# A change to a kernel

A Trainium2 kernel in Tile. Each change is traced through the code before it is run; then its result is given, and at the end why.

## The inputs

From the reference program:

~~~python
D_MODEL = 1024
BATCH = 1
SEQ = 1024
DEPTH = 2
GRID_W = 64
CTX_LEN = 256
EPS = 1e-6
LRU_WIDTH = D_MODEL
LRU_HEADS = 8
LRU_HEAD_DIM = LRU_WIDTH // LRU_HEADS
LRU_C = 8.0
CONV_W = 4
CONV_LEFT = 2
FNET_WIDTH = D_MODEL
FNET_GROUPS = 4
FNET_GROUP_DIM = FNET_WIDTH // FNET_GROUPS
EVEN_IN = 2 * (LRU_WIDTH + FNET_WIDTH)
EVEN_MIX = LRU_WIDTH + FNET_WIDTH
RET_HEADS = 4
RET_QK_DIM = D_MODEL // RET_HEADS
RET_V_DIM = 2 * D_MODEL // RET_HEADS
RET_QK = RET_HEADS * RET_QK_DIM
RET_MIX = RET_HEADS * RET_V_DIM
ODD_IN = 2 * RET_QK + 2 * RET_MIX
CHUNK = 128
ROPE_THETA = 10000.0
ROPE_FREQS = RET_QK_DIM // 4
kernel_name = 'hybrid_rglru_fourier_retention_prefix_trunk'
_drawn_inputs = setup_inputs
def setup_inputs(seed: int = 0):
    key = jax.random.key(seed)
    ks = jax.random.split(key, 21)
    n_even = (DEPTH + 1) // 2
    n_odd = DEPTH // 2
    f32 = jnp.float32
    def nrm(k, shape, scale):
        return scale * jax.random.normal(k, shape, f32)
    u = jax.random.uniform(ks[16], (n_even, 2, LRU_WIDTH), f32, 0.9, 0.999)
    a = u ** (1.0 / LRU_C)
    base_lg = jnp.log1p(-jnp.exp2(-5.0 - jnp.arange(RET_HEADS, dtype=f32)))
    return {
        'x': nrm(ks[0], (BATCH, SEQ, D_MODEL), 1.0),
        'c': nrm(ks[1], (BATCH, D_MODEL), 1.0),
        'ctx': nrm(ks[2], (BATCH, CTX_LEN, D_MODEL), 1.0),
        'c_ctx': nrm(ks[3], (D_MODEL,), 1.0),
        'mod_w': nrm(ks[4], (DEPTH, D_MODEL, 3 * D_MODEL), D_MODEL ** -0.5),
        'mod_b': nrm(ks[5], (DEPTH, 3 * D_MODEL), 0.01),
        'pre_g': 1.0 + nrm(ks[6], (DEPTH, D_MODEL), 0.02),
        'post_g': 1.0 + nrm(ks[7], (DEPTH, D_MODEL), 0.02),
        'mix_w_in': nrm(ks[8], (n_even, D_MODEL, EVEN_IN), D_MODEL ** -0.5),
        'mix_w_out': nrm(ks[9], (n_even, EVEN_MIX, D_MODEL), EVEN_MIX ** -0.5),
        'conv_w': nrm(ks[10], (n_even, CONV_W, LRU_WIDTH), CONV_W ** -0.5),
        'conv_b': nrm(ks[11], (n_even, LRU_WIDTH), 0.01),
        'lru_wa': nrm(ks[12], (n_even, 2, LRU_HEADS, LRU_HEAD_DIM, LRU_HEAD_DIM), LRU_HEAD_DIM ** -0.5),
        'lru_ba': nrm(ks[13], (n_even, 2, LRU_WIDTH), 0.01),
        'lru_wx': nrm(ks[14], (n_even, 2, LRU_HEADS, LRU_HEAD_DIM, LRU_HEAD_DIM), LRU_HEAD_DIM ** -0.5),
        'lru_bx': nrm(ks[15], (n_even, 2, LRU_WIDTH), 0.01),
        'lru_lam': jnp.log(a) - jnp.log1p(-a),
        'fnet_w': nrm(ks[17], (n_even, FNET_GROUPS, FNET_GROUP_DIM, FNET_GROUP_DIM), FNET_GROUP_DIM ** -0.5),
        'ret_w_in': nrm(ks[18], (n_odd, D_MODEL, ODD_IN), D_MODEL ** -0.5),
        'ret_w_out': nrm(ks[19], (n_odd, RET_MIX, D_MODEL), RET_MIX ** -0.5),
        'ret_log_gamma': base_lg * jnp.exp(nrm(ks[20], (n_odd, 2, RET_HEADS), 0.05)),
    }
def setup_inputs(seed=0):
    import zlib
    import numpy as np
    out = dict(_drawn_inputs(seed))
    spreads = {}
    factors = {'post_g': 2.754, 'conv_b': 4.414, 'lru_ba': 30.412, 'lru_bx': 8.0}
    for name, (base, spread) in spreads.items():
        noise = np.random.default_rng([zlib.crc32(name.encode()), seed]).standard_normal(out[name].shape)
        drawn = base * np.exp(spread * noise) if base else spread * noise
        out[name] = jnp.asarray(drawn.astype(out[name].dtype))
    for name, factor in factors.items():
        out[name] = (out[name] * factor).astype(out[name].dtype)
    return out
~~~

## The kernel

This version passes the check below. Parts that the changes do not touch are left out, as marked.

~~~python
from contextlib import ExitStack
import numpy as np
import concourse.bass as bass
import concourse.tile as tile
from concourse import mybir
F32 = mybir.dt.float32
F32R = mybir.dt.float32r
AF = mybir.ActivationFunctionType
ALU = mybir.AluOpType
AX = mybir.AxisListType
PSUM = bass.MemoryType.PSUM
DRAM = bass.MemoryType.DRAM
P = 128
D = 1024
T = 1024
TC = 256
NT = T + TC
KT = D // P
EPS = 1e-6
H = 4
NCH = T // P
CHUNKS = [(0, 256), (256, 512), (768, 512)]
def build(nc, tc, I, out, dbg=None):
    ctx = ExitStack()
    with ctx:
        _build(ctx, nc, tc, I, out, dbg or {})
def _build(ctx, nc, tc, I, out, dbg):
    def mm(o, a, b, start, stop):
        nc.tensor.matmul(o, lhsT=a, rhs=b, start=start, stop=stop)
    def low(o, x, h, eng=None):
        hh = h.bitcast(F32)
        if eng is nc.gpsimd:
            nc.gpsimd.tensor_tensor(out=o, in0=x, in1=hh, op=ALU.subtract)
        else:
            nc.vector.tensor_tensor(out=o, in0=x, in1=hh, op=ALU.subtract)
    def split(x, h, l, he="a", le="v"):
        if he == "a":
            nc.scalar.copy(h, x)
        else:
            nc.vector.tensor_copy(h, x)
        low(l, x, h, nc.gpsimd if le == "g" else None)
    def acc3(o, ah, al, bh, bl, start, stop):
        mm(o, ah, bh, start, False)
        mm(o, ah, bl, False, False)
        mm(o, al, bh, False, stop)
    def pool(name, bufs=1, side=None, space=None):
        kw = dict(name=name, bufs=bufs)
        if side:
            kw["side"] = side
        if space:
            kw["space"] = space
        if space is not DRAM:
            kw["reuse_waits"] = "tile"
        return tc.alloc_tile_pool(**kw)
    dram = pool("dram", space=DRAM)
    yb_d = dram.tile([KT, P, NT], F32, name="yb_d")
    x1_d = dram.tile([KT, P, T], F32, name="x1_d")
    qs_d = dram.tile([H, P, NCH, 384], F32, name="qs_d")
    k_d = dram.tile([H, 10, P, 256], F32, name="k_d")
    v_d = dram.tile([H, 10, P, 512], F32, name="v_d")
    g_d = dram.tile([H, P, NCH, 4, P], F32, name="g_d")
    cp = pool("const")
    ones = cp.tile([P, P], F32, name="ones")
    nc.vector.memset(ones, 1.0)
    eps_t = cp.tile([P, 1], F32, name="eps_t")
    nc.vector.memset(eps_t, EPS)
    ident = cp.tile([P, P], F32, name="ident")
    nc.scalar.dma_start(ident, I["ident"])
    sel = cp.tile([P, 2], F32, name="sel")
    nc.scalar.dma_start(sel, I["sel"])
    modb = cp.tile([P, 2, 24], F32, name="modb")
    nc.scalar.dma_start(modb, I["modb"])
    gcol = cp.tile([P, 2, 2, 8], F32, name="gcol")
    nc.scalar.dma_start(gcol, I["gcol"])
    convw = cp.tile([P, 5, 8], F32, name="convw")
    nc.scalar.dma_start(convw, I["convw"])
    lrub = cp.tile([P, 3, 2, 8], F32, name="lrub")
    nc.scalar.dma_start(lrub, I["lrub"])
    cc = cp.tile([P, 8, 2], F32, name="cc")
    nc.scalar.dma_start(cc, I["cc"])
    s32 = cp.tile([P, 8, 32], F32, name="s32")
    nc.vector.memset(s32, 0.0)
    nc.scalar.activation(s32[:, :, 0:2], cc, AF.Silu)
    gs = cp.tile([P, 2, 8, 2], F32, name="gs")
    sh = cp.tile([P, 2, 8, 2], F32, name="sh")
    gp = cp.tile([P, 2, 8, 2], F32, name="gp")
    sc1 = cp.tile([P, 2, 8], F32, name="sc1")
    nc.vector.tensor_scalar(out=sc1, in0=modb[:, :, 8:16], scalar1=1.0, scalar2=None, op0=ALU.add)
    sp8 = cp.tile([P, 2, 8], F32, name="sp8")
    sn8 = cp.tile([P, 2, 8], F32, name="sn8")
    def softplus():
        t = [cp.tile([P, 2, 8], F32, name=f"spt{i}") for i in range(5)]
        lam = lrub[:, 2]
        nc.vector.tensor_scalar(out=t[0], in0=lam, scalar1=-1.0, scalar2=None, op0=ALU.mult)
        nc.vector.tensor_tensor(out=t[1], in0=t[0], in1=lam, op=ALU.max)
        nc.scalar.activation(t[2], t[1], AF.Exp, scale=-1.0)
        nc.vector.tensor_scalar(out=t[3], in0=t[2], scalar1=2.0, scalar2=None, op0=ALU.add)
        nc.vector.reciprocal(t[1], t[3])
        nc.vector.tensor_tensor(out=t[2], in0=t[2], in1=t[1], op=ALU.mult)
        nc.vector.tensor_tensor(out=t[3], in0=t[2], in1=t[2], op=ALU.mult)
        nc.vector.tensor_scalar(out=t[4], in0=t[3], scalar1=1.0 / 19, scalar2=None, op0=ALU.mult)
        for n in (17, 15, 13, 11, 9, 7, 5, 3):
            nc.vector.scalar_tensor_tensor(out=t[4], in0=t[4], scalar=1.0 / n, in1=t[3], op0=ALU.add, op1=ALU.mult)
        nc.vector.scalar_tensor_tensor(out=t[4], in0=t[4], scalar=1.0, in1=t[2], op0=ALU.add, op1=ALU.mult)
        nc.vector.tensor_scalar(out=t[0], in0=t[0], scalar1=0.0, scalar2=None, op0=ALU.max)
        nc.vector.scalar_tensor_tensor(out=t[4], in0=t[4], scalar=2.0, in1=t[0], op0=ALU.mult, op1=ALU.add)
        nc.vector.tensor_scalar(out=sp8, in0=t[4], scalar1=8.0, scalar2=None, op0=ALU.mult)
        nc.vector.tensor_scalar(out=sn8, in0=t[4], scalar1=-8.0, scalar2=None, op0=ALU.mult)
    def mod_piece(pl, psl, src):
        raw = pl.tile([P, 8, 256], F32, tag="modw", name="modw")
        nc.sync.dma_start(raw, src)
        a = psl.tile([P, 512], F32, tag="aux", name="mod_a", bufs=4)
        for k in range(8):
            j = k % 4
            nc.tensor.matmul(a[32 * j:32 * j + 32, 0:256], lhsT=s32[:, k, :], rhs=raw[:, k, :],
                             start=(k < 4), stop=(k >= 4), tile_position=(0, 32 * j))
        r = pl.tile([P, 256], F32, tag="modr", name="modr")
        nc.vector.tensor_copy(r, a[:, 0:256])
        c4 = psl.tile([P, 512], F32, tag="aux", name="mod_c", bufs=4)
        for h in range(2):
            mm(c4[:, 2 * h:2 * h + 2], r[:, h * P:(h + 1) * P], sel, True, True)
        return c4
    def mod_pre(pl, psl, l, f):
        c4 = mod_piece(pl, psl, I["modA"][l, f])
        nc.vector.tensor_scalar(out=sh[:, l, f, :], in0=c4[:, 0:2], scalar1=modb[:, l, f:f + 1], scalar2=None, op0=ALU.add)
        nc.vector.tensor_scalar(out=gs[:, l, f, :], in0=c4[:, 2:4], scalar1=sc1[:, l, f:f + 1],
                                scalar2=gcol[:, 0, l, f:f + 1], op0=ALU.add, op1=ALU.mult)
    def mod_gate(pl, psl, l, i):
        c4 = mod_piece(pl, psl, I["modG"][l, i])
        for h in range(2):
            f = 2 * i + h
            nc.vector.tensor_scalar(out=gp[:, l, f, :], in0=c4[:, 2 * h:2 * h + 2], scalar1=modb[:, l, 16 + f:17 + f],
                                    scalar2=gcol[:, 1, l, f:f + 1], op0=ALU.add, op1=ALU.mult)
    def rstd_into(r, ss):
        nc.scalar.activation(r, ss, AF.Sqrt, bias=eps_t, scale=1.0 / D)
        nc.vector.reciprocal(r, r)
    xp = pool("xop")
    def xtile(k):
        return (xp.tile([P, NT], F32R, tag=f"xh{k}", name=f"xh{k}"), xp.tile([P, NT], F32R, tag=f"xl{k}", name=f"xl{k}"))
    wp = pool("w0", side="right")
    fc = pool("fconst")
    ps = pool("ps0", space=PSUM)
    def wtile(src, off=0):
        raw = wp.tile([P, 8, P], F32, tag="wr", name="wr", bufs=2)
        wh = wp.tile([P, 8, P], F32R, tag="wh", name="wh", bufs=2)
        wl = wp.tile([P, 8, P], F32R, tag="wl", name="wl", bufs=2)
        if off:
            with tc.high_priority(offset=off):
                nc.sync.dma_start(raw, src)
                split(raw, wh, wl)
        else:
            nc.sync.dma_start(raw, src)
            split(raw, wh, wl)
        return wh, wl
    hx = [None] * KT
    sp = pool("start")
    xr = []
    for f in range(KT):
        t = sp.tile([P, NT], F32, tag=f"xr{f}", name=f"xr{f}")
# ... lines 160 to 162 left out
    sst = [ps.tile([P, 512], F32, tag="mm", name="ss", bufs=4) for _ in CHUNKS]
    for f in range(KT):
        for i, (c0, cn) in enumerate(CHUNKS):
            sq = sp.tile([P, 512], F32, tag="sq", name="sq", bufs=3)
            nc.scalar.activation(sq[:, :cn], xr[f][:, c0:c0 + cn], AF.Square)
            mm(sst[i][:, :cn], ones, sq[:, :cn], f == 0, f == KT - 1)
    rs = sp.tile([P, NT], F32, name="rs")
    for i, (c0, cn) in enumerate(CHUNKS):
        rstd_into(rs[:, c0:c0 + cn], sst[i][:, :cn])
    for f in range(KT):
        mod_pre(sp, ps, 0, f)
        hx[f] = xtile(f)
        hh, hl = hx[f]
        for c0, cn in CHUNKS:
# ... lines 177 to 183 left out
    def proj0(n, off):
        wh, wl = wtile(I["win"][n], off)
        for c0, cn in CHUNKS:
            o = ps.tile([P, 512], F32, tag="mm", name="pj", bufs=4)
            for k in range(KT):
                hh, hl = hx[k]
                acc3(o[:, :cn], wh[:, k, :], wl[:, k, :], hh[:, c0:c0 + cn], hl[:, c0:c0 + cn], k == 0, k == KT - 1)
            yield c0, cn, o
    dft = {}
    cts = fc.tile([P, 260], F32, name="cts")
    nc.scalar.dma_start(cts, I["dftx"])
    cd = fc.tile([P, 2, 2, 256], F32, name="cd")
    nc.scalar.dma_start(cd, I["cd"])
    dh = fc.tile([P, 2, 1028], F32R, name="dh")
    dl = fc.tile([P, 2, 1028], F32R, name="dl")
    COSE, COSO, SINE, SINO = (0, 258), (258, 256), (514, 256), (770, 258)
    fp = pool("four")
    for j in range(2):
        for b in range(2):
            s = slice(b * 514, (b + 1) * 514)
            dr = fp.tile([P, 514], F32, tag="fw", name="dr", bufs=1)
            nc.scalar.dma_start(dr, I["dftc"][:, j, s])
            split(dr, dh[:, j, s], dl[:, j, s])
    for g in range(4):
        fw = fp.tile([P, 2, 256], F32, tag="fw", name="fw")
        nc.sync.dma_start(fw, I["fw"][g])
        cw = []
        for m in range(2):
            pc = ps.tile([P, 2, 256], F32, tag="aux", name="cwp", bufs=4)
# ... lines 213 to 215 left out
            f_ = fp.tile([P, 2, 256], F32, tag=f"cwf{m}", name=f"cwf{m}")
            h_ = fp.tile([P, 2, 256], F32R, tag=f"cwh{m}", name=f"cwh{m}")
            l_ = fp.tile([P, 2, 256], F32R, tag=f"cwl{m}", name=f"cwl{m}")
# ... lines 219 to 223 left out
        for ct in range(2):
            z = fp.tile([P, NT + 2], F32, tag="z", name="z", bufs=1)
# ... lines 226 to 230 left out
            s2 = fp.tile([P, 4], F32, tag="zsp", name="zsp", bufs=2)
            zz = []
            for e, op in ((0, ALU.add), (1, ALU.subtract)):
                w = fp.tile([P, 512], F32, tag=f"ze{e}", name=f"ze{e}", bufs=1)
                wc = fp.tile([P, P], F32, tag=f"zc{e}", name=f"zc{e}", bufs=2)
# ... lines 236 to 239 left out
                wh = fp.tile([P, 512], F32R, tag=f"zh{e}", name=f"zh{e}", bufs=2)
                wl = fp.tile([P, 512], F32R, tag=f"zl{e}", name=f"zl{e}", bufs=2)
# ... lines 242 to 247 left out
        A = {}
        Ac = []
        for e in range(2):
            f_, h_, l_ = cw[e]
            for par in range(2):
                pa = ps.tile([P, 2, 256], F32, tag="aux", name="pa", bufs=4)
# ... lines 254 to 258 left out
                ah = fp.tile([P, 2, 256], F32R, tag=f"ah{e}{par}", name="ah")
                al = fp.tile([P, 2, 256], F32R, tag=f"al{e}{par}", name="al")
                split(pa, ah, al)
                A[e, par] = (ah, al)
            pa = ps.tile([P, 2, 256], F32, tag="aux", name="pac", bufs=4)
            for ct in range(2):
                mm(pa[:, 0, :], zf[ct][e][0], f_[:, ct, :], ct == 0, ct == 1)
            a = fp.tile([P, 256], F32, tag=f"ac{e}", name="ac")
            nc.scalar.copy(a, pa[:, 0, :])
            Ac.append(a)
        for ct in range(2):
            cs = slice(ct * P, (ct + 1) * P)
            pn = ps.tile([P, 512], F32, tag="aux", name="pn", bufs=4)
            for k in range(2):
                mm(pn[:, 0:2], cw[0][0][:, k, cs], zsp[k][:, 0:2], k == 0, k == 1)
            nb = fp.tile([P, 4], F32, tag="nb", name="nb", bufs=2)
            nc.vector.tensor_copy(nb[:, 0:2], pn[:, 0:2])
            nc.vector.tensor_scalar(out=nb[:, 2:4], in0=pn[:, 0:2], scalar1=-1.0, scalar2=None, op0=ALU.mult)
            def dftmm(e, par, blk):
                o = ps.tile([P, 512], F32, tag="aux", name="pd", bufs=4)
                b0, bn = blk
                ah, al = A[e, par]
                for j in range(2):
                    acc3(o[:, :bn], ah[:, j, cs], al[:, j, cs], dh[:, j, b0:b0 + bn], dl[:, j, b0:b0 + bn], j == 0, j == 1)
                return o
            pe = dftmm(0, 0, COSE)
            po = dftmm(0, 1, COSO)
            spe = fp.tile([P, 258], F32, tag="spe", name="spe")
            nc.scalar.activation(spe[:, 0:258:2], pe[:, 0:258:2], AF.Identity, bias=nb[:, 0:1], scale=1.0)
            nc.scalar.activation(spe[:, 1:258:2], pe[:, 1:258:2], AF.Identity, bias=nb[:, 2:3], scale=1.0)
            u = fp.tile([P, 256], F32, tag="u", name="u")
# ... lines 290 to 294 left out
            sqe = fp.tile([P, 256], F32, tag="sqe", name="sqe")
            nc.scalar.copy(sqe, qe[:, 0:256])
            v = fp.tile([P, 256], F32, tag="v", name="v")
# ... lines 298 to 300 left out
            y = fp.tile([P, NT], F32, tag="y", name="y", bufs=2)
            L = TC
# ... lines 303 to 308 left out
            pcx = ps.tile([P, 2, 130], F32, tag="aux", name="pcx", bufs=4)
            for e in range(2):
                mm(pcx[:, e, :], Ac[e][:, cs], cts[:, e * 130:(e + 1) * 130], True, True)
            spc = fp.tile([P, 130], F32, tag="spc", name="spc")
# ... lines 313 to 316 left out
            for c0, cn, o in proj0(24 + 2 * g + ct, 120):
                s = fp.tile([P, 512], F32, tag="sgb", name="sgb", bufs=2)[:, :cn]
# ... lines 319 to 325 left out
    yap = pool("ya", side="right")
    lp = pool("lru")
    ya = []
    softplus()
    NZ = NT + 2
    ZCH = [(0, 256), (258, 512), (770, 512)]
    last_sqrt = None
    def after(ins, prev):
        if prev is not None:
            tc.add_manual_dep(ins, prev.name, mybir.DependencyInfo(mybir.DependencyClass.NoSync, mybir.DependencyReason.DATA),
                              reason="table order")
    for n in range(8):
        xa = lp.tile([P, NZ + 4], F32, tag="xa", name="xa", bufs=1)
# ... lines 339 to 341 left out
        for c0, cn, o in proj0(n, 140):
            d0 = c0 + 2 if c0 == 0 else c0 + 4
            nc.scalar.copy(xa[:, d0:d0 + cn], o[:, :cn])
        z = lp.tile([P, NZ], F32, tag="z", name="zl", bufs=1)
        nc.scalar.activation(z, xa[:, 0:NZ], AF.Identity, bias=convw[:, 4, n:n + 1], scale=convw[:, 0, n:n + 1])
# ... lines 347 to 352 left out
        zh = lp.tile([P, NZ], F32R, tag="zh", name="zlh", bufs=1)
        zl = lp.tile([P, NZ], F32R, tag="zl", name="zll", bufs=1)
        split(z, zh, zl, le="g")
        gr = lp.tile([P, 4, P], F32, tag="gr", name="gr", bufs=1)
        gh = lp.tile([P, 4, P], F32R, tag="gh", name="gh", bufs=2)
        gl = lp.tile([P, 4, P], F32R, tag="gl", name="gl", bufs=2)
        with tc.high_priority(offset=100):
            nc.sync.dma_start(gr, I["lruw"][n])
            split(gr, gh, gl)
        yt = yap.tile([P, NT], F32, tag=f"ya{n}", name=f"ya{n}")
        first_sig = []
        prev_y = {}
        steps = []
        for d in range(2):
            order = [0, 1, 2] if d == 0 else [0, 2, 1]
            for ci in order:
                steps.append((d, ci))
        rt, it, tt, at = {}, {}, {}, {}
        lastins = last_sqrt
        sigs = []
        for d, ci in steps:
            z0, cn = ZCH[ci]
            for gi, dst in ((0, rt), (1, it)):
                o = ps.tile([P, 512], F32, tag="aux", name="pg", bufs=4)
                acc3(o[:, :cn], gh[:, 2 * d + gi, :], gl[:, 2 * d + gi, :], zh[:, z0:z0 + cn], zl[:, z0:z0 + cn], True, True)
                t = lp.tile([P, 512], F32, tag=f"g{gi}", name=f"g{gi}", bufs=3)
                ins = nc.scalar.activation(t[:, :cn], o[:, :cn], AF.Sigmoid, bias=lrub[:, gi, d, n:n + 1], scale=1.0)
                sigs.append(ins)
                dst[d, ci] = t
        hprev = {}
        for d, ci in steps:
            z0, cn = ZCH[ci]
            r, i_ = rt[d, ci][:, :cn], it[d, ci][:, :cn]
            t = lp.tile([P, 512], F32, tag="tt", name="tt", bufs=2)[:, :cn]
            nc.scalar.activation(t, r, AF.Tanh, scale=sp8[:, d, n:n + 1])
            nc.scalar.activation(r, r, AF.Exp, scale=sn8[:, d, n:n + 1])
            a2 = lp.tile([P, 512], F32, tag="a2", name="a2", bufs=1)[:, :cn]
            nc.scalar.activation(a2, r, AF.Square)
            nc.vector.scalar_tensor_tensor(out=t, in0=a2, scalar=1.0, in1=t, op0=ALU.add, op1=ALU.mult)
            nc.scalar.activation(t, t, AF.Sqrt)
            nc.vector.tensor_tensor(out=i_, in0=i_, in1=z[:, z0:z0 + cn], op=ALU.mult)
            nc.vector.tensor_tensor(out=t, in0=t, in1=i_, op=ALU.mult)
            y0 = CHUNKS[ci][0]
            if d == 0:
                o = yt[:, y0:y0 + cn]
                init = 0.0 if ci == 0 else yt[:, y0 - 1:y0]
                nc.vector.tensor_tensor_scan(out=o, data0=r, data1=t, initial=init, op0=ALU.mult, op1=ALU.add)
            else:
                hb = lp.tile([P, 512], F32, tag="hb", name="hb", bufs=3)
                init = 0.0 if ci == 0 else hprev["b"]
                nc.vector.tensor_tensor_scan(out=hb[:, 0:cn][:, ::-1], data0=r[:, ::-1], data1=t[:, ::-1], initial=init,
                                             op0=ALU.mult, op1=ALU.add)
                hprev["b"] = hb[:, 0:1]
                hprev[ci] = hb
        for ci in (0, 2, 1):
            y0, cn = CHUNKS[ci]
            nc.vector.tensor_tensor(out=yt[:, y0:y0 + cn], in0=yt[:, y0:y0 + cn], in1=hprev[ci][:, :cn], op=ALU.add)
        for c0, cn, o in proj0(16 + n, 140):
            s = lp.tile([P, 512], F32, tag="sga", name="sga", bufs=2)[:, :cn]
            nc.scalar.activation(s, o[:, :cn], AF.Sigmoid)
            nc.vector.tensor_tensor(out=s, in0=o[:, :cn], in1=s, op=ALU.mult)
            nc.vector.tensor_tensor(out=yt[:, c0:c0 + cn], in0=yt[:, c0:c0 + cn], in1=s, op=ALU.mult)
        ya.append(yt)
        if "ya" in dbg:
            nc.sync.dma_start(dbg["ya"][n], yt)
    lp.release()
    ap_ = pool("acc")
    acc = [ap_.tile([P, NT], F32, tag=f"acc{f}", name=f"acc{f}") for f in range(KT)]
    ep = pool("ep")
    yx = []
    for k in range(KT):
        hh, hl = xtile(k)
        raw = ep.tile([P, NT], F32, tag="ybr", name="ybr", bufs=2)
# ... lines 426 to 428 left out
    def outproj0(f, half, xs):
        wh, wl = wtile(I["wout0"][f, half], 120)
        for c0, cn in CHUNKS:
            o = ps.tile([P, 512], F32, tag="mm", name="po", bufs=4)
            for k in range(KT):
                hh, hl = xs[k]
                acc3(o[:, :cn], wh[:, k, :], wl[:, k, :], hh[:, c0:c0 + cn], hl[:, c0:c0 + cn], k == 0, k == KT - 1)
            yield c0, cn, o
    for f in range(KT):
        for c0, cn, o in outproj0(f, 1, yx):
            nc.scalar.copy(acc[f][:, c0:c0 + cn], o[:, :cn])
    ax = []
    for k in range(KT):
        hh, hl = xtile(k)
        split(ya[k], hh, hl)
        ax.append((hh, hl))
    ssum = ep.tile([P, NT], F32, name="ssum")
    for f in range(KT):
        for c0, cn, o in outproj0(f, 0, ax):
# ... lines 448 to 451 left out
            else:
                sq = ep.tile([P, 512], F32, tag="sq", name="sq", bufs=2)[:, :cn]
# ... lines 454 to 457 left out
    yap.release()
    wp.release()
    mp = pool("modp", side="right")
    for i in range(4):
        mod_gate(mp, ps, 0, i)
    for f in range(KT):
        mod_pre(mp, ps, 1, f)
    for i in range(4):
        mod_gate(mp, ps, 1, i)
    hx = [xtile(f) for f in range(KT)]
    np_ = pool("normp")
    for ci, (c0, cn) in enumerate(CHUNKS):
        s = slice(c0, c0 + cn)
        j = 1 if ci == 0 else 0
        o = ps.tile([P, 512], F32, tag="aux", name="ssb", bufs=4)
        mm(o[:, :cn], ones, ssum[:, s], True, True)
        r = np_.tile([P, 512], F32, tag="rs", name="rs1", bufs=2)[:, :cn]
        rstd_into(r, o[:, :cn])
        o2 = ps.tile([P, 512], F32, tag="aux", name="ssb2", bufs=4)
        for f in range(KT):
            xi = np_.tile([P, 512], F32, tag="xi", name="xi", bufs=2)[:, :cn]
# ... lines 479 to 486 left out
            sq = ep.tile([P, 512], F32, tag="sq", name="sq", bufs=2)[:, :cn]
            nc.scalar.activation(sq, acc[f][:, s], AF.Square)
            mm(o2[:, :cn], ones, sq, f == 0, f == KT - 1)
        r2 = np_.tile([P, 512], F32, tag="rs", name="rs2", bufs=2)[:, :cn]
# ... lines 491 to 498 left out
    mp.release()
# ... lines 500 to 503 left out
    ps = pool("ps1", space=PSUM)
# ... lines 505 to 507 left out
    rope = rp.tile([P, 2, T], F32, name="rope")
    nc.sync.dma_start(rope, I["rope"])
    mskE = rp.tile([P, 4, P], F32, name="mskE")
    nc.sync.dma_start(mskE, I["mskE"])
    lg = lc.tile([P, 8], F32, name="lg")
    nc.sync.dma_start(lg, I["lg"].partition_broadcast(P))
    kx = lc.tile([P, 6], F32, name="kx")
    nc.sync.dma_start(kx, I["kx"])
    qx = lc.tile([P, 2, P], F32, name="qx")
    nc.sync.dma_start(qx, I["qx"])
    qd = lc.tile([P, H, 2, P], F32, name="qd")
    kd = lc.tile([P, H, 6], F32, name="kd")
    cdec = lc.tile([P, 8], F32, name="cdec")
    msk = rp.tile([P, H, P], F32, name="msk")
    for d in range(2):
        for h in range(H):
# ... lines 524 to 527 left out
            t = rp.tile([P, P], F32, tag="mt", name="mt", bufs=2)
# ... lines 529 to 534 left out
    nc.scalar.activation(cdec, lg, AF.Exp, scale=128.0)
    nc.vector.tensor_scalar(out=kd, in0=kd, scalar1=1.0 / 16, scalar2=None, op0=ALU.mult)
    def w1tile(i, off):
        raw = w1.tile([P, 8, 256], F32, tag="wr", name="wr1", bufs=2)
        wh = w1.tile([P, 8, 256], F32R, tag="wh", name="wh1", bufs=2)
        wl = w1.tile([P, 8, 256], F32R, tag="wl", name="wl1", bufs=2)
        with tc.high_priority(offset=off):
            nc.sync.dma_start(raw, I["w1"][i])
            split(raw, wh, wl)
        return wh, wl
    fp = pool("fstage")
    for h in range(H):
        qs = fp.tile([P, NCH, 384], F32, tag="qs", name="qs", bufs=1)
        kt_ = fp.tile([P, 2, T], F32, tag="kt", name="kt", bufs=1)
        for which in range(2):
            wh, wl = w1tile(h * 6 + which, 150)
            for hf in range(2):
                c0 = TC + hf * 512
                pp = []
                for m in range(2):
                    o = ps.tile([P, 512], F32, tag="mm", name="pqk", bufs=4)
# ... lines 556 to 562 left out
                tm = [fp.tile([P, 512], F32, tag=f"rt{i}", name=f"rt{i}", bufs=1) for i in range(4)]
# ... lines 564 to 576 left out
            if which == 1:
                for j in range(2):
                    o = ps.tile([P, 512], F32, tag="v", name="pkc", bufs=2)
# ... lines 580 to 583 left out
                    t = fp.tile([P, 256], F32, tag="ks", name="ks", bufs=3)
                    nc.scalar.copy(t, o[:, 0:256])
                    nc.sync.dma_start(k_d[h, j], t)
        for c in range(NCH):
            cs = slice(c * P, (c + 1) * P)
            o = ps.tile([P, 384], F32, tag="kt", name="pkt", bufs=2)
            for m in range(2):
                nc.tensor.transpose(o[:, m * P:(m + 1) * P], kt_[:, m, cs], ident)
            t = fp.tile([P, 256], F32, tag="ks", name="ks", bufs=3)
# ... lines 593 to 598 left out
        for vh in range(2):
            wh, wl = w1tile(h * 6 + 2 + vh, 150)
            for j in range(10):
                o = ps.tile([P, 512], F32, tag="v", name="pv", bufs=2)
# ... lines 603 to 606 left out
                t = fp.tile([P, 256], F32, tag="vs", name="vs", bufs=3)
                nc.scalar.copy(t, o[:, 0:256])
                nc.sync.dma_start(v_d[h, j, :, vh * 256:(vh + 1) * 256], t)
        for gh_ in range(2):
            wh, wl = w1tile(h * 6 + 4 + gh_, 150)
            for m in range(2):
                for hf in range(2):
                    c0 = TC + hf * 512
                    o = ps.tile([P, 512], F32, tag="mm", name="pgt", bufs=4)
# ... lines 616 to 619 left out
                    t = fp.tile([P, 4, P], F32, tag="gt", name="gt", bufs=3)
# ... lines 621 to 627 left out
    ps = pool("ps2", space=PSUM)
    gp_ = pool("ret")
    hacc = [gp_.tile([P, T], F32, tag=f"ha{f}", name=f"ha{f}") for f in range(KT)]
    def load_kv(h, j):
        kr = gp_.tile([P, 256], F32, tag="kr", name="kr", bufs=3)
        vr = gp_.tile([P, 512], F32, tag="vr", name="vr", bufs=3)
        nc.sync.dma_start(kr, k_d[h, j])
        nc.sync.dma_start(vr, v_d[h, j])
        vh = gp_.tile([P, 512], F32R, tag="vh", name="vh", bufs=3)
        vl = gp_.tile([P, 512], F32R, tag="vl", name="vl", bufs=3)
        split(vr, vh, vl, le="g")
        return kr, vh, vl
    def kdec(kr, col):
        kh = gp_.tile([P, 256], F32R, tag="kh", name="kh", bufs=3)
        kl = gp_.tile([P, 256], F32R, tag="kl", name="kl", bufs=3)
        nc.scalar.activation(kh, kr, AF.Copy, scale=col)
        nc.vector.scalar_tensor_tensor(out=kl, in0=kr, scalar=col, in1=kh.bitcast(F32), op0=ALU.mult, op1=ALU.subtract)
        return kh, kl
    def dstate(ks, vs, m, o, start, stop):
        acc3(o, ks[0][:, m * P:(m + 1) * P], ks[1][:, m * P:(m + 1) * P], vs[0], vs[1], start, stop)
    def outproj1(h, hf, ys):
        for f in range(KT):
            raw = gp_.tile([P, 4, P], F32, tag="wr", name="wr2", bufs=2)
            wh = gp_.tile([P, 4, P], F32R, tag="wh", name="wh2", bufs=2)
            wl = gp_.tile([P, 4, P], F32R, tag="wl", name="wl2", bufs=2)
            nc.sync.dma_start(raw, I["wout1"][h, f])
            split(raw, wh, wl)
            o = ps.tile([P, 512], F32, tag="h", name="ph", bufs=2)
# ... lines 656 to 662 left out
    for h in range(H):
        kv = [load_kv(h, j) for j in range(2)]
        sf = gp_.tile([P, 2, 512], F32, tag="sf", name="sf", bufs=2)
        sb = [None] * NCH
        sb[7] = gp_.tile([P, 2, 512], F32, tag="sb", name="sb", bufs=9)
        for d, dst in ((1, sb[7]), (0, sf)):
            ks = [kdec(kv[j][0], kd[:, h, 2 + 2 * d + j:3 + 2 * d + j]) for j in range(2)]
            for m in range(2):
                o = ps.tile([P, 512], F32, tag="ds", name="pds", bufs=3)
# ... lines 672 to 674 left out
        for c in range(7, 0, -1):
            kr, vh, vl = load_kv(h, 2 + c)
            kb = kdec(kr, kd[:, h, 1:2])
            sb[c - 1] = gp_.tile([P, 2, 512], F32, tag="sb", name="sb", bufs=9)
            for m in range(2):
                o = ps.tile([P, 512], F32, tag="ds", name="pds", bufs=3)
# ... lines 681 to 684 left out
        for c in range(NCH):
            qr = gp_.tile([P, 384], F32, tag="qr", name="qr", bufs=2)
            nc.sync.dma_start(qr, qs_d[h, :, c, :])
            gt = gp_.tile([P, 4, P], F32, tag="gt", name="gt2", bufs=2)
# ... lines 689 to 691 left out
            sch = gp_.tile([P, P], F32R, tag="sch", name="sch", bufs=2)
            scl = gp_.tile([P, P], F32R, tag="scl", name="scl", bufs=2)
            split(qr[:, 256:384], sch, scl)
            o = ps.tile([P, 512], F32, tag="o", name="po", bufs=2)
            acc3(o, sch, scl, vh, vl, True, False)
            for d, st in ((0, sf), (1, sb[c])):
                q = gp_.tile([P, 2, P], F32, tag="qf", name="qf", bufs=2)
                qh = gp_.tile([P, 2, P], F32R, tag="qh", name="qh", bufs=2)
                ql = gp_.tile([P, 2, P], F32R, tag="ql", name="ql", bufs=2)
# ... lines 701 to 703 left out
                for m in range(2):
                    sth = gp_.tile([P, 512], F32R, tag=f"sh{d}{m}", name="sth", bufs=1)
                    stl = gp_.tile([P, 512], F32R, tag=f"sl{d}{m}", name="stl", bufs=1)
                    split(st[:, m, :], sth, stl, le="g" if d else "v")
                    acc3(o, qh[:, m, :], ql[:, m, :], sth, stl, False, d == 1 and m == 1)
            if "o" in dbg:
                od = gp_.tile([P, 512], F32, tag="od", name="od", bufs=1)
                nc.vector.tensor_copy(od, o)
                nc.sync.dma_start(dbg["o"][h, c], od)
            if c < 7:
                kf = kdec(kr, kd[:, h, 0:1])
                sf2 = gp_.tile([P, 2, 512], F32, tag="sf", name="sf", bufs=2)
                for m in range(2):
                    po = ps.tile([P, 512], F32, tag="ds", name="pds", bufs=3)
# ... lines 718 to 721 left out
            st6 = gp_.tile([P, 6], F32, tag="st6", name="st6", bufs=3)
            mv = gp_.tile([P, 4], F32, tag="mv", name="mv", bufs=3)
# ... lines 724 to 728 left out
            hn = gp_.tile([P, 512], F32, tag="hn", name="hn", bufs=2)
            nc.scalar.activation(hn, o, AF.Identity, bias=mv[:, 3:4], scale=mv[:, 2:3])
            pt = ps.tile([P, 4, P], F32, tag="t", name="pt", bufs=1)
            for m in range(4):
                nc.tensor.transpose(pt[:, m, :], hn[:, m * P:(m + 1) * P], ident)
            yf = gp_.tile([P, 4, P], F32, tag="yf", name="yf", bufs=1)
            nc.vector.tensor_tensor(out=yf, in0=pt, in1=gt, op=ALU.mult)
            if c % 4 == 0:
                ys = (gp_.tile([P, 4, 512], F32R, tag="yh", name="yh", bufs=2), gp_.tile([P, 4, 512], F32R, tag="yl", name="yl", bufs=2))
# ... lines 738 to 741 left out
    for hf in range(2):
        s = slice(hf * 512, (hf + 1) * 512)
        o = ps.tile([P, 512], F32, tag="o", name="ssb3", bufs=2)
        ss = gp_.tile([P, 512], F32, tag="sb", name="fss", bufs=9)
        for f in range(KT):
            if f == 0:
                nc.scalar.activation(ss, hacc[f][:, s], AF.Square)
            else:
                sq = gp_.tile([P, 512], F32, tag="vr", name="fsq", bufs=3)
# ... lines 751 to 753 left out
        r = gp_.tile([P, 512], F32, tag="sb", name="fr", bufs=9)
        rstd_into(r, o)
        for f in range(KT):
            xi = gp_.tile([P, 512], F32, tag="hn", name="fxi", bufs=2)
# ... lines 758 to 767 left out
def _consts():
# ... lines 769 to 771 left out
    sel = np.zeros((P, 2), f32)
# ... lines 773 to 779 left out
    def tw(s, n, fn):
        a = (s[..., None] * np.arange(n)) % T
        return (fn(2 * np.pi * a / T) / 32).astype(f32)
# ... lines 783 to 790 left out
    col = np.tile(np.arange(64, dtype=f32), 16)
# ... lines 792 to 798 left out
def _layout(x, c, ctx, c_ctx, mod_w, mod_b, pre_g, post_g, mix_w_in, mix_w_out, conv_w, conv_b,
# ... lines 800 to 805 left out
    m = mod_w.reshape(2, KT, P, 3, KT, P)
    a["modA"] = m[:, :, :, 0:2].transpose(0, 4, 2, 1, 3, 5).reshape(2, KT, P, KT, 256)
    a["modG"] = m[:, :, :, 2].reshape(2, KT, P, 4, 256).transpose(0, 3, 2, 1, 4)
# ... lines 809 to 826 left out
def kernel(**inputs):
# ... lines 828 to 830 left out
    arrays, I = {}, {}
    given = _layout(**{k: np.asarray(v) for k, v in inputs.items()})
    given.update(_consts())
    for name, v in given.items():
        v = np.ascontiguousarray(v)
        arrays[f"in_{name}"] = v
        I[name] = nc.dram_tensor(f"in_{name}", v.shape, mybir.dt.from_np(v.dtype), kind="ExternalInput").ap()
    out = nc.dram_tensor("out", (P, KT, T), F32, kind="ExternalOutput").ap()
# ... lines 839 to 844 left out
~~~

## The check

Each version is built for the chip and then run in the instruction-level simulator with its race detector on. The run must end, and the outputs must be finite and agree with the reference within bounds. A version can fail by a data race, a semaphore race, a deadlock, NaN or inf, wrong values, a read of memory that it has not written, or a refusal by the build. The simulator fills memory that was never written with NaN and refuses most reads of bytes that still belong to an earlier tile. Tile gives a tile its slot at its first write; tiles of one tag take their slots in the order in which the code first writes them, while other ready work may be reordered; a deadlock over slots is found when the kernel is built. The race detector takes semaphore waits and drains, with what follows from them, as order. Queue order serves between TensorE's matmuls and transposes, except in the row-tile case below; on another engine it does not order a compute instruction's write after an earlier compute instruction's read, whatever the distance. It also counts as data races, when nothing orders them, two engines on one PSUM bank and 32-partition quadrant, reads included; two matmuls from different row tiles of one tiling mode into one bank and quadrant; and two Pool instructions in which different Q7 cores both read or both write the same 16 partitions, the cores being counted from each operand's start partition. A wait on an engine's compute instruction covers its earlier compute instructions. Most reads of SBUF or PSUM bytes last written under another tensor's name are refused, padding included.

## Change 1, to the kernel above

~~~diff
--- before.py
+++ after.py
@@ -19,6 +19,7 @@
 EPS = 1e-6
 H = 4
 NCH = T // P
+WRB = 3
 CHUNKS = [(0, 256), (256, 512), (768, 512)]
 def build(nc, tc, I, out, dbg=None):
     ctx = ExitStack()
@@ -53,6 +54,7 @@
             kw["reuse_waits"] = "tile"
         return tc.alloc_tile_pool(**kw)
     dram = pool("dram", space=DRAM)
+    ya_d = dram.tile([KT, P, NT], F32, name="ya_d")
     yb_d = dram.tile([KT, P, NT], F32, name="yb_d")
     x1_d = dram.tile([KT, P, T], F32, name="x1_d")
     qs_d = dram.tile([H, P, NCH, 384], F32, name="qs_d")
@@ -106,30 +108,25 @@
         nc.vector.scalar_tensor_tensor(out=t[4], in0=t[4], scalar=2.0, in1=t[0], op0=ALU.mult, op1=ALU.add)
         nc.vector.tensor_scalar(out=sp8, in0=t[4], scalar1=8.0, scalar2=None, op0=ALU.mult)
         nc.vector.tensor_scalar(out=sn8, in0=t[4], scalar1=-8.0, scalar2=None, op0=ALU.mult)
-    def mod_piece(pl, psl, src):
-        raw = pl.tile([P, 8, 256], F32, tag="modw", name="modw")
-        nc.sync.dma_start(raw, src)
-        a = psl.tile([P, 512], F32, tag="aux", name="mod_a", bufs=4)
+    def mod_cols(l, part, f):
+        raw = wp.tile([P, 8, P], F32, tag="wr", name="modw", bufs=WRB)
+        nc.sync.dma_start(raw, I["modw"][l, part * 8 + f])
+        a = ps.tile([P, 512], F32, tag="aux", name="mod_a", bufs=4)
         for k in range(8):
             j = k % 4
-            nc.tensor.matmul(a[32 * j:32 * j + 32, 0:256], lhsT=s32[:, k, :], rhs=raw[:, k, :],
+            nc.tensor.matmul(a[32 * j:32 * j + 32, 0:P], lhsT=s32[:, k, :], rhs=raw[:, k, :],
                              start=(k < 4), stop=(k >= 4), tile_position=(0, 32 * j))
-        r = pl.tile([P, 256], F32, tag="modr", name="modr")
-        nc.vector.tensor_copy(r, a[:, 0:256])
-        c4 = psl.tile([P, 512], F32, tag="aux", name="mod_c", bufs=4)
-        for h in range(2):
-            mm(c4[:, 2 * h:2 * h + 2], r[:, h * P:(h + 1) * P], sel, True, True)
-        return c4
-    def mod_pre(pl, psl, l, f):
-        c4 = mod_piece(pl, psl, I["modA"][l, f])
-        nc.vector.tensor_scalar(out=sh[:, l, f, :], in0=c4[:, 0:2], scalar1=modb[:, l, f:f + 1], scalar2=None, op0=ALU.add)
-        nc.vector.tensor_scalar(out=gs[:, l, f, :], in0=c4[:, 2:4], scalar1=sc1[:, l, f:f + 1],
-                                scalar2=gcol[:, 0, l, f:f + 1], op0=ALU.add, op1=ALU.mult)
-    def mod_gate(pl, psl, l, i):
-        c4 = mod_piece(pl, psl, I["modG"][l, i])
-        for h in range(2):
-            f = 2 * i + h
-            nc.vector.tensor_scalar(out=gp[:, l, f, :], in0=c4[:, 2 * h:2 * h + 2], scalar1=modb[:, l, 16 + f:17 + f],
+        r = wp.tile([P, P], F32, tag="modr", name="modr", bufs=2)
+        nc.vector.tensor_copy(r, a[:, 0:P])
+        c = ps.tile([P, 512], F32, tag="aux", name="mod_c", bufs=4)
+        mm(c[:, 0:2], r, sel, True, True)
+        if part == 0:
+            nc.vector.tensor_scalar(out=sh[:, l, f, :], in0=c[:, 0:2], scalar1=modb[:, l, f:f + 1], scalar2=None, op0=ALU.add)
+        elif part == 1:
+            nc.vector.tensor_scalar(out=gs[:, l, f, :], in0=c[:, 0:2], scalar1=sc1[:, l, f:f + 1],
+                                    scalar2=gcol[:, 0, l, f:f + 1], op0=ALU.add, op1=ALU.mult)
+        else:
+            nc.vector.tensor_scalar(out=gp[:, l, f, :], in0=c[:, 0:2], scalar1=modb[:, l, 16 + f:17 + f],
                                     scalar2=gcol[:, 1, l, f:f + 1], op0=ALU.add, op1=ALU.mult)
     def rstd_into(r, ss):
         nc.scalar.activation(r, ss, AF.Sqrt, bias=eps_t, scale=1.0 / D)
@@ -141,7 +138,7 @@
     fc = pool("fconst")
     ps = pool("ps0", space=PSUM)
     def wtile(src, off=0):
-        raw = wp.tile([P, 8, P], F32, tag="wr", name="wr", bufs=2)
+        raw = wp.tile([P, 8, P], F32, tag="wr", name="wr", bufs=WRB)
         wh = wp.tile([P, 8, P], F32R, tag="wh", name="wh", bufs=2)
         wl = wp.tile([P, 8, P], F32R, tag="wl", name="wl", bufs=2)
         if off:
@@ -170,7 +167,8 @@
     for i, (c0, cn) in enumerate(CHUNKS):
         rstd_into(rs[:, c0:c0 + cn], sst[i][:, :cn])
     for f in range(KT):
-        mod_pre(sp, ps, 0, f)
+        mod_cols(0, 0, f)
+        mod_cols(0, 1, f)
         hx[f] = xtile(f)
         hh, hl = hx[f]
         for c0, cn in CHUNKS:
@@ -204,6 +202,7 @@
             dr = fp.tile([P, 514], F32, tag="fw", name="dr", bufs=1)
             nc.scalar.dma_start(dr, I["dftc"][:, j, s])
             split(dr, dh[:, j, s], dl[:, j, s])
+    rest = [(0, 2, f) for f in range(KT)] + [(1, p, f) for p in range(3) for f in range(KT)]
     for g in range(4):
         fw = fp.tile([P, 2, 256], F32, tag="fw", name="fw")
         nc.sync.dma_start(fw, I["fw"][g])
@@ -228,6 +227,8 @@
             for c0, cn, o in proj0(8 + 2 * g + ct, 120):
                 d0 = T + 1 if c0 == 0 else c0 - TC
                 nc.scalar.copy(z[:, d0:d0 + cn], o[:, :cn])
+            for _ in range(2):
+                mod_cols(*rest.pop(0))
             s2 = fp.tile([P, 4], F32, tag="zsp", name="zsp", bufs=2)
             zz = []
             for e, op in ((0, ALU.add), (1, ALU.subtract)):
@@ -298,7 +299,7 @@
             nc.vector.tensor_tensor(out=v, in0=sqe, in1=qo[:, 0:256], op=ALU.add)
             x = sqe
             nc.vector.tensor_tensor(out=x, in0=sqe, in1=qo[:, 0:256], op=ALU.subtract)
-            y = fp.tile([P, NT], F32, tag="y", name="y", bufs=2)
+            y = fp.tile([P, NT], F32, tag="y", name="y", bufs=1)
             L = TC
             nc.vector.tensor_tensor(out=y[:, L:L + 256], in0=u, in1=v, op=ALU.subtract)
             nc.vector.tensor_tensor(out=y[:, L + 1023:L + 768:-1], in0=u[:, 1:], in1=v[:, 1:], op=ALU.add)
@@ -323,18 +324,22 @@
         nc.sync.dma_start(dbg["yb"], yb_d)
     fp.release()
     fc.release()
-    yap = pool("ya", side="right")
     lp = pool("lru")
-    ya = []
     softplus()
     NZ = NT + 2
     ZCH = [(0, 256), (258, 512), (770, 512)]
-    last_sqrt = None
-    def after(ins, prev):
-        if prev is not None:
-            tc.add_manual_dep(ins, prev.name, mybir.DependencyInfo(mybir.DependencyClass.NoSync, mybir.DependencyReason.DATA),
+    tab = [None]
+    def intab(ins):
+        if tab[0] is not None:
+            tc.add_manual_dep(ins.ins, tab[0].ins.name, mybir.DependencyInfo(mybir.DependencyClass.NoSync, mybir.DependencyReason.DATA),
                               reason="table order")
+        tab[0] = ins
     for n in range(8):
+        sga = lp.tile([P, NT], F32, tag="sga", name="sga", bufs=2)
+        for c0, cn, o in proj0(16 + n, 140):
+            s = sga[:, c0:c0 + cn]
+            intab(nc.scalar.activation(s, o[:, :cn], AF.Sigmoid))
+            nc.vector.tensor_tensor(out=s, in0=o[:, :cn], in1=s, op=ALU.mult)
         xa = lp.tile([P, NZ + 4], F32, tag="xa", name="xa", bufs=1)
         nc.gpsimd.memset(xa[:, 0:2], 0.0)
         nc.gpsimd.memset(xa[:, 258:260], 0.0)
@@ -343,7 +348,8 @@
             d0 = c0 + 2 if c0 == 0 else c0 + 4
             nc.scalar.copy(xa[:, d0:d0 + cn], o[:, :cn])
         z = lp.tile([P, NZ], F32, tag="z", name="zl", bufs=1)
-        nc.scalar.activation(z, xa[:, 0:NZ], AF.Identity, bias=convw[:, 4, n:n + 1], scale=convw[:, 0, n:n + 1])
+        nc.vector.tensor_scalar(out=z, in0=xa[:, 0:NZ], scalar1=convw[:, 0, n:n + 1], scalar2=convw[:, 4, n:n + 1],
+                                op0=ALU.mult, op1=ALU.add)
         for tap in range(1, 4):
             nc.vector.scalar_tensor_tensor(out=z, in0=xa[:, tap:tap + NZ], scalar=convw[:, tap, n:n + 1], in1=z,
                                            op0=ALU.mult, op1=ALU.add)
@@ -352,69 +358,44 @@
             nc.sync.dma_start(dbg["z"][n, :, 256:], z[:, 258:])
         zh = lp.tile([P, NZ], F32R, tag="zh", name="zlh", bufs=1)
         zl = lp.tile([P, NZ], F32R, tag="zl", name="zll", bufs=1)
-        split(z, zh, zl, le="g")
+        split(z, zh, zl, he="v", le="g")
         gr = lp.tile([P, 4, P], F32, tag="gr", name="gr", bufs=1)
         gh = lp.tile([P, 4, P], F32R, tag="gh", name="gh", bufs=2)
         gl = lp.tile([P, 4, P], F32R, tag="gl", name="gl", bufs=2)
         with tc.high_priority(offset=100):
             nc.sync.dma_start(gr, I["lruw"][n])
-            split(gr, gh, gl)
-        yt = yap.tile([P, NT], F32, tag=f"ya{n}", name=f"ya{n}")
-        first_sig = []
-        prev_y = {}
-        steps = []
+            split(gr, gh, gl, he="v")
+        r = [lp.tile([P, NT], F32, tag=f"r{d}", name=f"r{d}", bufs=1) for d in range(2)]
+        b = [lp.tile([P, NT], F32, tag=f"b{d}", name=f"b{d}", bufs=1) for d in range(2)]
+        t = [lp.tile([P, NT], F32, tag=f"t{d}", name=f"t{d}", bufs=1) for d in range(2)]
         for d in range(2):
-            order = [0, 1, 2] if d == 0 else [0, 2, 1]
-            for ci in order:
-                steps.append((d, ci))
-        rt, it, tt, at = {}, {}, {}, {}
-        lastins = last_sqrt
-        sigs = []
-        for d, ci in steps:
-            z0, cn = ZCH[ci]
-            for gi, dst in ((0, rt), (1, it)):
-                o = ps.tile([P, 512], F32, tag="aux", name="pg", bufs=4)
-                acc3(o[:, :cn], gh[:, 2 * d + gi, :], gl[:, 2 * d + gi, :], zh[:, z0:z0 + cn], zl[:, z0:z0 + cn], True, True)
-                t = lp.tile([P, 512], F32, tag=f"g{gi}", name=f"g{gi}", bufs=3)
-                ins = nc.scalar.activation(t[:, :cn], o[:, :cn], AF.Sigmoid, bias=lrub[:, gi, d, n:n + 1], scale=1.0)
-                sigs.append(ins)
-                dst[d, ci] = t
-        hprev = {}
-        for d, ci in steps:
-            z0, cn = ZCH[ci]
-            r, i_ = rt[d, ci][:, :cn], it[d, ci][:, :cn]
-            t = lp.tile([P, 512], F32, tag="tt", name="tt", bufs=2)[:, :cn]
-            nc.scalar.activation(t, r, AF.Tanh, scale=sp8[:, d, n:n + 1])
-            nc.scalar.activation(r, r, AF.Exp, scale=sn8[:, d, n:n + 1])
-            a2 = lp.tile([P, 512], F32, tag="a2", name="a2", bufs=1)[:, :cn]
-            nc.scalar.activation(a2, r, AF.Square)
-            nc.vector.scalar_tensor_tensor(out=t, in0=a2, scalar=1.0, in1=t, op0=ALU.add, op1=ALU.mult)
-            nc.scalar.activation(t, t, AF.Sqrt)
-            nc.vector.tensor_tensor(out=i_, in0=i_, in1=z[:, z0:z0 + cn], op=ALU.mult)
-            nc.vector.tensor_tensor(out=t, in0=t, in1=i_, op=ALU.mult)
-            y0 = CHUNKS[ci][0]
-            if d == 0:
-                o = yt[:, y0:y0 + cn]
-                init = 0.0 if ci == 0 else yt[:, y0 - 1:y0]
-                nc.vector.tensor_tensor_scan(out=o, data0=r, data1=t, initial=init, op0=ALU.mult, op1=ALU.add)
-            else:
-                hb = lp.tile([P, 512], F32, tag="hb", name="hb", bufs=3)
-                init = 0.0 if ci == 0 else hprev["b"]
-                nc.vector.tensor_tensor_scan(out=hb[:, 0:cn][:, ::-1], data0=r[:, ::-1], data1=t[:, ::-1], initial=init,
-                                             op0=ALU.mult, op1=ALU.add)
-                hprev["b"] = hb[:, 0:1]
-                hprev[ci] = hb
-        for ci in (0, 2, 1):
-            y0, cn = CHUNKS[ci]
-            nc.vector.tensor_tensor(out=yt[:, y0:y0 + cn], in0=yt[:, y0:y0 + cn], in1=hprev[ci][:, :cn], op=ALU.add)
-        for c0, cn, o in proj0(16 + n, 140):
-            s = lp.tile([P, 512], F32, tag="sga", name="sga", bufs=2)[:, :cn]
-            nc.scalar.activation(s, o[:, :cn], AF.Sigmoid)
-            nc.vector.tensor_tensor(out=s, in0=o[:, :cn], in1=s, op=ALU.mult)
-            nc.vector.tensor_tensor(out=yt[:, c0:c0 + cn], in0=yt[:, c0:c0 + cn], in1=s, op=ALU.mult)
-        ya.append(yt)
-        if "ya" in dbg:
-            nc.sync.dma_start(dbg["ya"][n], yt)
+            for gi, dst in ((0, r[d]), (1, b[d])):
+                for (z0, cn), (c0, _) in zip(ZCH, CHUNKS):
+                    o = ps.tile([P, 512], F32, tag="aux", name="pg", bufs=4)
+                    acc3(o[:, :cn], gh[:, 2 * d + gi, :], gl[:, 2 * d + gi, :], zh[:, z0:z0 + cn], zl[:, z0:z0 + cn], True, True)
+                    intab(nc.scalar.activation(dst[:, c0:c0 + cn], o[:, :cn], AF.Sigmoid, bias=lrub[:, gi, d, n:n + 1], scale=1.0))
+            nc.vector.tensor_tensor(out=b[d][:, 0:TC], in0=b[d][:, 0:TC], in1=z[:, 0:TC], op=ALU.mult)
+            nc.vector.tensor_tensor(out=b[d][:, TC:], in0=b[d][:, TC:], in1=z[:, TC + 2:], op=ALU.mult)
+        for d in range(2):
+            intab(nc.scalar.activation(t[d], r[d], AF.Tanh, scale=sp8[:, d, n:n + 1]))
+        for d in range(2):
+            intab(nc.scalar.activation(r[d], r[d], AF.Exp, scale=sn8[:, d, n:n + 1]))
+            a2 = lp.tile([P, NT], F32, tag="a2", name="a2", bufs=1)
+            nc.scalar.activation(a2, r[d], AF.Square)
+            nc.vector.scalar_tensor_tensor(out=t[d], in0=a2, scalar=1.0, in1=t[d], op0=ALU.add, op1=ALU.mult)
+        for d in range(2):
+            intab(nc.scalar.activation(t[d], t[d], AF.Sqrt))
+            nc.vector.tensor_tensor(out=b[d], in0=b[d], in1=t[d], op=ALU.mult)
+        nc.vector.tensor_tensor_scan(out=t[0], data0=r[0], data1=b[0], initial=0.0, op0=ALU.mult, op1=ALU.add)
+        nc.vector.tensor_tensor_scan(out=t[1][:, 0:TC][:, ::-1], data0=r[1][:, 0:TC][:, ::-1], data1=b[1][:, 0:TC][:, ::-1],
+                                     initial=0.0, op0=ALU.mult, op1=ALU.add)
+        nc.vector.tensor_tensor_scan(out=t[1][:, TC:][:, ::-1], data0=r[1][:, TC:][:, ::-1], data1=b[1][:, TC:][:, ::-1],
+                                     initial=t[1][:, 0:1], op0=ALU.mult, op1=ALU.add)
+        nc.vector.tensor_tensor(out=t[0], in0=t[0], in1=t[1], op=ALU.add)
+        nc.vector.tensor_tensor(out=sga, in0=t[0], in1=sga, op=ALU.mult)
+        nc.sync.dma_start(ya_d[n], sga)
+    if "ya" in dbg:
+        nc.sync.dma_start(dbg["ya"], ya_d)
     lp.release()
     ap_ = pool("acc")
     acc = [ap_.tile([P, NT], F32, tag=f"acc{f}", name=f"acc{f}") for f in range(KT)]
@@ -422,7 +403,7 @@
     yx = []
     for k in range(KT):
         hh, hl = xtile(k)
-        raw = ep.tile([P, NT], F32, tag="ybr", name="ybr", bufs=2)
+        raw = ep.tile([P, NT], F32, tag="ybr", name="ybr", bufs=3)
         nc.sync.dma_start(raw, yb_d[k])
         split(raw, hh, hl)
         yx.append((hh, hl))
@@ -440,7 +421,9 @@
     ax = []
     for k in range(KT):
         hh, hl = xtile(k)
-        split(ya[k], hh, hl)
+        raw = ep.tile([P, NT], F32, tag="ybr", name="yar", bufs=3)
+        nc.sync.dma_start(raw, ya_d[k])
+        split(raw, hh, hl)
         ax.append((hh, hl))
     ssum = ep.tile([P, NT], F32, name="ssum")
     for f in range(KT):
@@ -455,15 +438,7 @@
                 nc.vector.tensor_tensor(out=ssum[:, s], in0=ssum[:, s], in1=sq, op=ALU.add)
         if "y0" in dbg:
             nc.sync.dma_start(dbg["y0"][f], acc[f])
-    yap.release()
     wp.release()
-    mp = pool("modp", side="right")
-    for i in range(4):
-        mod_gate(mp, ps, 0, i)
-    for f in range(KT):
-        mod_pre(mp, ps, 1, f)
-    for i in range(4):
-        mod_gate(mp, ps, 1, i)
     hx = [xtile(f) for f in range(KT)]
     np_ = pool("normp")
     for ci, (c0, cn) in enumerate(CHUNKS):
@@ -496,7 +471,6 @@
             nc.scalar.activation(a, a, AF.Identity, bias=sh[:, 1, f, j:j + 1], scale=gs[:, 1, f, j:j + 1])
             nc.vector.tensor_copy(hh[:, s], a)
             low(hl[:, s], a, hh[:, s], nc.gpsimd)
-    mp.release()
     np_.release()
     ep.release()
     ap_.release()
@@ -803,9 +777,7 @@
     a["xT"] = x[0].T.reshape(KT, P, T).transpose(1, 0, 2)
     a["cT"] = ctx[0].T.reshape(KT, P, TC).transpose(1, 0, 2)
     a["cc"] = np.stack([c[0].reshape(KT, P).T, c_ctx.reshape(KT, P).T], axis=2)
-    m = mod_w.reshape(2, KT, P, 3, KT, P)
-    a["modA"] = m[:, :, :, 0:2].transpose(0, 4, 2, 1, 3, 5).reshape(2, KT, P, KT, 256)
-    a["modG"] = m[:, :, :, 2].reshape(2, KT, P, 4, 256).transpose(0, 3, 2, 1, 4)
+    a["modw"] = mod_w.reshape(2, KT, P, 24, P).transpose(0, 3, 2, 1, 4)
     a["modb"] = mod_b.reshape(2, 24, P).transpose(2, 0, 1)
     a["gcol"] = np.stack([pre_g, post_g]).reshape(2, 2, KT, P).transpose(3, 0, 1, 2)
     a["win"] = mix_w_in[0].reshape(KT, P, 32, P).transpose(2, 1, 0, 3)
~~~

### Trace

1. Hunks in order.
- `WRB = 3`: a constant.
- `ya_d`: a new DRAM tile [8, 128, 1280].
- `mod_piece`, `mod_pre` and `mod_gate` become `mod_cols(l, part, f)`, with tags `wr` (shared with `wtile`), `modr` and `aux`.
- `wtile`: `wr` goes from 2 to 3 buffers.
- Start loop: `mod_cols(0, 0, f)` and `mod_cols(0, 1, f)`.
- `rest` list before the `g` loop, and two `rest.pop(0)` calls per `ct`.
- `y` goes from 2 buffers to 1.
- LRU loop rewritten: the gate projection comes first, tiles are full width, `intab` chains ACT instructions, and the result goes to `ya_d`.
- `ybr` goes to 3 buffers, and `ax` is loaded from `ya_d`.
- The `modp` block and the `yap` pool are removed.
- `_layout`: `modA` and `modG` become `modw`.

2. Layout and arithmetic of `mod_cols`. `mod_w.reshape(2, KT, P, 24, P).transpose(0, 3, 2, 1, 4)` has axes (layer, block, p, k, column). `I["modw"][l, part * 8 + f]` is therefore [128, 8, 128], the shape of `raw`. Blocks 0-7, 8-15 and 16-23 are shift, scale and gate, matching `modb[:, l, f]`, `sc1` (made from `modb[:, :, 8:16]`) and `modb[:, l, 16 + f]`. In the k loop, k=0..3 start quadrants 0..3 and k=4..7 add to the same quadrants. All use row tile 0, so only column tiles differ. The Trainium skill says zero regions are per bank and quadrant, so the start at k=1 leaves quadrant 0's bits alone. The copy `a[:, 0:P]` reads all four written quadrants, and `mm(c[:, 0:2], r, sel, True, True)` folds them. The shapes are legal.

3. Slots of `wr`: can mixing modulation and weight tiles close a cycle? Each modulation tile is freed after its eight matmuls. These need an `aux` bank, which DVE evacuates through `modr` (2 buffers). Each weight tile is freed by its `split`, needing `wh`/`wl` slots that earlier projections free. Every wait printed points to earlier code. No cycle appears in the Fourier trips (g=0, ct=0), (g=2, ct=0) or (g=3, ct=1).

4. Space in the Fourier phase. `wp` gains one `wr` buffer, 8·128·4 = 4096 bytes, and two `modr`, 2·512 = 1024: in all 5120. `y` loses one buffer of 1280·4 = 5120. The net change is 0 bytes per partition against a version that fits.

5. Space in the LRU phase. `xop`: 16·5120 = 81920. `wp`: 12288 + 8192 + 8192 + 1024 = 29696. `lru`: `sga` 10240, `xa` 5144, `z`/`zh`/`zl` 15384, `gr`/`gh`/`gl` 10240, `r`/`b`/`t` 30720 and `a2` 5120, in all 76848. The sum is 188464, plus under 4 KiB of constants, below the roughly 208 KiB usable on trn2. The start phase loses the old 8192-byte `modw` tile and 1024-byte `modr`. The later phase loses eight `ya` tiles (40960) and gains one `ybr` (5120).

6. Which (l, part, f) are computed? `rest = [(0, 2, f) for f in range(KT)] + [(1, p, f) for p in range(3) for f in range(KT)]` has 8 + 24 = 32 entries. The pops sit inside `for g in range(4)` and `for ct in range(2)`, under `for _ in range(2)`: 4·2·2 = 16.
- (g=0, ct=0) pops (0,2,0), (0,2,1).
- (g=2, ct=0) pops (1,0,0), (1,0,1).
- (g=3, ct=1) pops (1,0,6), (1,0,7).

Entries (1,1,0..7) and (1,2,0..7) stay in the list.

7. Is there another call that drains them? The diff's only other calls are `mod_cols(0, 0, f)` and `mod_cols(0, 1, f)`. The new LRU loop has none. Omitted unchanged lines cannot use `rest`, which this change introduces. The removed block held `mod_pre(mp, ps, 1, f)` and `mod_gate(mp, ps, 1, i)`, formerly the printed writers of layer 1. So `sh[:, 1]` is written, while `gs[:, 1]` and `gp[:, 1]` are not.

8. Who reads them? Context in the norm section shows `nc.scalar.activation(a, a, AF.Identity, bias=sh[:, 1, f, j:j + 1], scale=gs[:, 1, f, j:j + 1])`. In the first trip ci=0 makes j=1 and f=0, so the scale operand is `gs[:, 1, 0, 1]`. `gs` is a `const` tile, allocated once; its layer-0 half is written in the start loop and the layer-1 half by nothing. The read is of never-written bytes, which the simulator fills with NaN. It is certain on every schedule. The final use of `gp[:, 1]` is in left-out lines.

9. LRU order and slots. `intab` chains in code order: `sga` sigmoids, gate sigmoids, Tanh, Exp, Sqrt, then the next n's sigmoids. `proj0(16 + n + 1)` may hold three of four `mm` banks until n's Sqrt issues. That Sqrt needs n's gates in `aux` and n's earlier `proj0(n)`, so the chain runs backward in code only and no cycle closes. The `.ins` attribute of a returned instruction is not confirmed by printed lines.

10. LRU values. Gates read `zh` at `ZCH` offsets and write at `CHUNKS` offsets, covering all 1280 columns; `b[d][:, TC:]` times `z[:, TC + 2:]` is 1024 by 1024. The forward scan runs through 0..1279, as the old chained chunks did. The backward scan does 255..0, then 1279..256 from `t[1][:, 0:1]`, equal to the old order 0, 2, 1. Scan output overwrites `t[0]` after `b[0]` consumed it. `z` on VectorE takes two fp32 pointer scalars, legal as sharing a dtype. `sga` is fully written before the final product.

11. `ya_d[n]` is written by the DMA from `sga` for n=0..7 and read back under the same tile name into `yar`; Tile tracks that dependency. With three `ybr` buffers, reuse follows each `split`.

12. Ranking. The build shows no printed overflow or slot cycle, and races are left to Tile's ordering with no printed gap. The certain fault is in steps 6 to 8: half the `rest` list is never run, so the layer-1 norm scale is read unwritten. It would surface as a read of uninitialised memory; if that read were let through, NaN would follow at the same instruction. The forecast is a failure by reading never-written memory.

Verdict before the run: it reads memory that it has not written, or goes out of bounds (chance of passing: 3 in 100).

### Result

The version read memory that it had not written, or went out of bounds.

~~~text
RuntimeError: Attempt to read data for sbuf tensor gs_88 (id: 16) accessed memory that's uninitialized
~~~

## Trying a fix

Steps 6 to 8 found it: the message's `gs_88` (id 16) is likely the tile `gs`, whose layer-1 half stays unwritten because 16 pops serve 32 `rest` entries. The eight Fourier passes need four pops each, which also writes `gp[:, 1]`, while `wp` and `ps` are open.

~~~diff
--- before.py
+++ after.py
@@ -228,5 +228,5 @@
                 d0 = T + 1 if c0 == 0 else c0 - TC
                 nc.scalar.copy(z[:, d0:d0 + cn], o[:, :cn])
-            for _ in range(2):
+            for _ in range(4):
                 mod_cols(*rest.pop(0))
             s2 = fp.tile([P, 4], F32, tag="zsp", name="zsp", bufs=2)
~~~

With 4·2·4 = 32 pops the list ends exactly empty, so `gs[:, 1]` and `gp[:, 1]` are written before the norm section. No tile or byte is added; `wr`, `modr` and `aux` only turn over more often, and every wait points to earlier code. The failed run got past the build, so `.ins` in `intab` holds. What remains is a race or a wrong value behind the first fault, in parts that the stopped run had not reached. Chance of passing: 92 in 100.

The patched version passed the check.

The run confirms that four pops a pass cure the fault: layer 1's scale and gate are now computed, not merely made readable (the patched version was not run on a chip). No order is added beyond the extra calls' own waits, and no part of the change is given up; in the code, all modulation calls now stand before the LRU phase. Draining the rest of `rest` after the `g` loop, before `wp.release()`, would by the code also mend it.

## Why change 1 failed

The deciding rule, that bytes must be written before they are read, is in the stated check. Before the change, `mod_pre(mp, ps, 1, f)` and `mod_gate(mp, ps, 1, i)` protected these lines by straight calls over every block. A chip would be harmed too: by the code, the layer-1 scale and gate are never computed, so whatever the memory held would be used (not run).

The trace in hindsight. The forecast was right. Step 6 decided it by its count of the pops, with step 7 excluding another drain and step 8 naming the reader. Recounting gives the same numbers: in the failing version the (g=2, ct=0) trip starts at entry 8, (1, 0, 0), and the LRU-phase sum is 188464 bytes. Step 9 left `.ins` unconfirmed; the run got past the build, and the patched version keeps `intab`, so that doubt closes. Step 8 left the use of `gp[:, 1]` to left-out lines; no run shows that read. It is not a separate fault, since the patched version's last eight pops write it.

To carry over. When a change replaces straight calls by a work list popped inside loops, multiply the trip counts, compare with the list's length, and check that each buffer slice the removed calls wrote is still written before its reader.
